# Reordered start and end of the S5 scan phase, GLU weight pieces brought forward, and an earlier norm in the last MLP

A Trainium2 kernel in raw Bass, reviewed for correctness before it was run.

## The reference

~~~python
import math
import jax, jax.numpy as jnp
from jax import lax
import numpy as np
D_MODEL = 2048
BATCH = 1
SEQ = 256
DEPTH = 2
CHUNK = 64
EPS = 1e-6
D_MIX = D_MODEL
D_LRU = D_MIX // 2
LRU_BLOCKS = 16
LRU_BLOCK = D_LRU // LRU_BLOCKS
CONV_WIDTH = 4
LRU_C = 8.0
HEAD_DIM = 64
N_Q_HEADS = (D_MIX - D_LRU) // HEAD_DIM
N_KV_HEADS = 2
Q_PER_KV = N_Q_HEADS // N_KV_HEADS
Q_DIM = N_Q_HEADS * HEAD_DIM
KV_DIM = N_KV_HEADS * HEAD_DIM
IN_COLS = 2 * D_LRU + Q_DIM + 2 * KV_DIM
WINDOW = 128
WINDOW_CHUNKS = WINDOW // CHUNK
S5_GROUP = 16
S5_GROUPS = D_MODEL // S5_GROUP
S5_STATE = 64
D_FF = 4 * D_MODEL
N_EVEN = (DEPTH + 1) // 2
N_ODD = DEPTH // 2
NEG_INF = -1e30
kernel_name = "hybrid_rglru_swa_sink_s5_trunk"
def rmsnorm(x, g):
    xf = x.astype(jnp.float32)
    y = xf * lax.rsqrt(jnp.mean(xf * xf, axis=-1, keepdims=True) + EPS) * g.astype(jnp.float32)
    return y.astype(x.dtype)
def _linear_combine(c1, c2):
    a1, b1 = c1
    a2, b2 = c2
    return a1 * a2, a2 * b1 + b2
def causal_depthwise_conv(x, w, b):
    L = x.shape[1]
    xp = jnp.pad(x, ((0, 0), (CONV_WIDTH - 1, 0), (0, 0)))
    y = b + xp[:, 0:L] * w[0]
    for k in range(1, CONV_WIDTH):
        y = y + xp[:, k:k + L] * w[k]
    return y
def rg_lru(x, w_a, b_a, w_x, b_x, lam):
    B_, L, _ = x.shape
    xf = x.astype(jnp.float32)
    xb = xf.reshape(B_, L, LRU_BLOCKS, LRU_BLOCK)
    r = jax.nn.sigmoid(jnp.einsum('blhi,hij->blhj', xb, w_a.astype(jnp.float32)).reshape(B_, L, D_LRU)
                       + b_a.astype(jnp.float32))
    i = jax.nn.sigmoid(jnp.einsum('blhi,hij->blhj', xb, w_x.astype(jnp.float32)).reshape(B_, L, D_LRU)
                       + b_x.astype(jnp.float32))
    log_a = -LRU_C * r * jax.nn.softplus(-lam.astype(jnp.float32))
    a = jnp.exp(log_a)
    u = jnp.sqrt(-jnp.expm1(2.0 * log_a)) * (i * xf)
    _, h = lax.associative_scan(_linear_combine, (a, u), axis=1)
    return h
def swa_sink_attention(q, k, v, q_gain, k_gain, sinks):
    B_, L = q.shape[:2]
    n_chunks = L // CHUNK
    q = rmsnorm(q.astype(jnp.float32), q_gain)
    k = rmsnorm(k.astype(jnp.float32), k_gain)
    v = v.astype(jnp.float32)
    qc = q.reshape(B_, n_chunks, CHUNK, N_KV_HEADS, Q_PER_KV, HEAD_DIM)
    def band(t):
        t = t.reshape(B_, n_chunks, CHUNK, N_KV_HEADS, HEAD_DIM)
        tp = jnp.pad(t, ((0, 0), (WINDOW_CHUNKS - 1, 0), (0, 0), (0, 0), (0, 0)))
        return jnp.concatenate([tp[:, s:s + n_chunks] for s in range(WINDOW_CHUNKS)], axis=2)
    kb, vb = band(k), band(v)
    chunk_idx = jnp.arange(n_chunks)[:, None]
    key_slot = jnp.arange(WINDOW_CHUNKS * CHUNK)[None, :] // CHUNK
    valid = chunk_idx >= (WINDOW_CHUNKS - 1 - key_slot)
    scores = jnp.einsum('bnqkgd,bnjkd->bnkgqj', qc, kb) * (HEAD_DIM ** -0.5)
    scores = jnp.where(valid[None, :, None, None, None, :], scores, NEG_INF)
    sink = sinks.astype(jnp.float32).reshape(N_KV_HEADS, Q_PER_KV)[None, None, :, :, None, None]
    m = jnp.maximum(jnp.max(scores, axis=-1, keepdims=True), sink)
    p = jnp.exp(scores - m)
    denom = jnp.sum(p, axis=-1, keepdims=True) + jnp.exp(sink - m)
    o = jnp.einsum('bnkgqj,bnjkd->bnqkgd', p / denom, vb)
    return o.reshape(B_, L, Q_DIM)
def s5_grouped(u, lam_re, lam_im, log_step, b_re, b_im, c_re, c_im, d_skip):
    B_, L, _ = u.shape
    uf = u.astype(jnp.float32).reshape(B_, L, S5_GROUPS, S5_GROUP)
    lam = lax.complex(lam_re.astype(jnp.float32), lam_im.astype(jnp.float32))
    step = jnp.exp(log_step.astype(jnp.float32))[:, None]
    lam_bar = jnp.exp(lam * step)
    b = lax.complex(b_re.astype(jnp.float32), b_im.astype(jnp.float32))
    b_bar = ((lam_bar - 1.0) / lam)[:, :, None] * b
    bu = jnp.einsum('blgh,gph->blgp', uf.astype(jnp.complex64), b_bar)
    a = jnp.broadcast_to(lam_bar, bu.shape)
    _, h = lax.associative_scan(_linear_combine, (a, bu), axis=1)
    c = lax.complex(c_re.astype(jnp.float32), c_im.astype(jnp.float32))
    y = jnp.real(jnp.einsum('blgp,ghp->blgh', h, c)) \
        + d_skip.astype(jnp.float32).reshape(S5_GROUPS, S5_GROUP) * uf
    return y.reshape(B_, L, D_MODEL)
def setup_inputs(seed: int = 0) -> dict:
    key = jax.random.key(seed)
    ks = jax.random.split(key, 32)
    f32 = jnp.float32
    nrm = lambda k, shape, s: jax.random.normal(k, shape, f32) * s
    x = jax.random.normal(ks[0], (BATCH, SEQ, D_MODEL), f32)
    mix_norm_e = 1.0 + nrm(ks[1], (N_EVEN, D_MODEL), 0.02)
    w_in_e = nrm(ks[2], (N_EVEN, D_MODEL, IN_COLS), D_MODEL ** -0.5)
    conv_w = nrm(ks[3], (N_EVEN, CONV_WIDTH, D_LRU), CONV_WIDTH ** -0.5)
    conv_b = nrm(ks[4], (N_EVEN, D_LRU), 0.01)
    lru_wa = nrm(ks[5], (N_EVEN, LRU_BLOCKS, LRU_BLOCK, LRU_BLOCK), LRU_BLOCK ** -0.5)
    lru_ba = nrm(ks[6], (N_EVEN, D_LRU), 0.01)
    lru_wx = nrm(ks[7], (N_EVEN, LRU_BLOCKS, LRU_BLOCK, LRU_BLOCK), LRU_BLOCK ** -0.5)
    lru_bx = nrm(ks[8], (N_EVEN, D_LRU), 0.01)
    a_pow = jax.random.uniform(ks[9], (N_EVEN, D_LRU), f32, 0.9, 0.999)
    s = a_pow ** (1.0 / LRU_C)
    lru_lambda = jnp.log(s) - jnp.log1p(-s)
    q_gain = 1.0 + nrm(ks[10], (N_EVEN, HEAD_DIM), 0.02)
    k_gain = 1.0 + nrm(ks[11], (N_EVEN, HEAD_DIM), 0.02)
    sinks = nrm(ks[12], (N_EVEN, N_Q_HEADS), 0.5)
    w_out_e = nrm(ks[13], (N_EVEN, D_MIX, D_MODEL), D_MIX ** -0.5)
    mix_norm_o = 1.0 + nrm(ks[14], (N_ODD, D_MODEL), 0.02)
    n_idx = jnp.broadcast_to(jnp.arange(S5_STATE, dtype=f32), (N_ODD, S5_GROUPS, S5_STATE))
    s5_lam_re = -0.5 + nrm(ks[15], (N_ODD, S5_GROUPS, S5_STATE), 0.01)
    s5_lam_im = jnp.pi * n_idx + nrm(ks[16], (N_ODD, S5_GROUPS, S5_STATE), 0.01)
    s5_log_step = jax.random.uniform(ks[17], (N_ODD, S5_GROUPS), f32, math.log(1e-3), math.log(1e-1))
    s5_b_re = nrm(ks[18], (N_ODD, S5_GROUPS, S5_STATE, S5_GROUP), (2 * S5_GROUP) ** -0.5)
    s5_b_im = nrm(ks[19], (N_ODD, S5_GROUPS, S5_STATE, S5_GROUP), (2 * S5_GROUP) ** -0.5)
    s5_c_re = nrm(ks[20], (N_ODD, S5_GROUPS, S5_GROUP, S5_STATE), 0.5)
    s5_c_im = nrm(ks[21], (N_ODD, S5_GROUPS, S5_GROUP, S5_STATE), 0.5)
    s5_d = nrm(ks[22], (N_ODD, D_MODEL), 1.0)
    w_glu = nrm(ks[23], (N_ODD, D_MODEL, 2 * D_MODEL), D_MODEL ** -0.5)
    ffn_norm = 1.0 + nrm(ks[24], (DEPTH, D_MODEL), 0.02)
    w_up = nrm(ks[25], (DEPTH, D_MODEL, D_FF), D_MODEL ** -0.5)
    w_down = nrm(ks[26], (DEPTH, D_FF, D_MODEL), D_FF ** -0.5)
    return {"x": x, "mix_norm_e": mix_norm_e, "w_in_e": w_in_e, "conv_w": conv_w, "conv_b": conv_b,
            "lru_wa": lru_wa, "lru_ba": lru_ba, "lru_wx": lru_wx, "lru_bx": lru_bx,
            "lru_lambda": lru_lambda, "q_gain": q_gain, "k_gain": k_gain, "sinks": sinks,
            "w_out_e": w_out_e, "mix_norm_o": mix_norm_o, "s5_lam_re": s5_lam_re,
            "s5_lam_im": s5_lam_im, "s5_log_step": s5_log_step, "s5_b_re": s5_b_re,
            "s5_b_im": s5_b_im, "s5_c_re": s5_c_re, "s5_c_im": s5_c_im, "s5_d": s5_d,
            "w_glu": w_glu, "ffn_norm": ffn_norm, "w_up": w_up, "w_down": w_down}
def reference(x, mix_norm_e, w_in_e, conv_w, conv_b, lru_wa, lru_ba, lru_wx, lru_bx, lru_lambda,
              q_gain, k_gain, sinks, w_out_e, mix_norm_o, s5_lam_re, s5_lam_im, s5_log_step,
              s5_b_re, s5_b_im, s5_c_re, s5_c_im, s5_d, w_glu, ffn_norm, w_up, w_down):
    B_, L, _ = x.shape
    split_at = [D_LRU, 2 * D_LRU, 2 * D_LRU + Q_DIM, 2 * D_LRU + Q_DIM + KV_DIM]
    for layer in range(DEPTH):
        j = layer // 2
        if layer % 2 == 0:
            h = rmsnorm(x, mix_norm_e[j])
            proj = h @ w_in_e[j]
            x_br, gate_br, q, k, v = jnp.split(proj, split_at, axis=-1)
            x_br = causal_depthwise_conv(x_br, conv_w[j], conv_b[j])
            y_lru = rg_lru(x_br, lru_wa[j], lru_ba[j], lru_wx[j], lru_bx[j], lru_lambda[j]) \
                * jax.nn.gelu(gate_br.astype(jnp.float32))
            y_att = swa_sink_attention(q.reshape(B_, L, N_Q_HEADS, HEAD_DIM),
                                       k.reshape(B_, L, N_KV_HEADS, HEAD_DIM),
                                       v.reshape(B_, L, N_KV_HEADS, HEAD_DIM),
                                       q_gain[j], k_gain[j], sinks[j])
            mixed = jnp.concatenate([y_lru, y_att], axis=-1).astype(x.dtype)
            x = x + mixed @ w_out_e[j]
        else:
            h = rmsnorm(x, mix_norm_o[j])
            y = s5_grouped(h, s5_lam_re[j], s5_lam_im[j], s5_log_step[j], s5_b_re[j], s5_b_im[j],
                           s5_c_re[j], s5_c_im[j], s5_d[j])
            g = jax.nn.gelu(y).astype(x.dtype) @ w_glu[j]
            val, gate = jnp.split(g, 2, axis=-1)
            x = x + val * jax.nn.sigmoid(gate)
        h = rmsnorm(x, ffn_norm[layer])
        x = x + jnp.square(jax.nn.relu(h @ w_up[layer])) @ w_down[layer]
    return x
_drawn_inputs = setup_inputs
def setup_inputs(seed=0):
    import zlib
    import numpy as np
    out = dict(_drawn_inputs(seed))
    spreads = {}
    factors = {'mix_norm_e': 6.058,
     'conv_b': 8.342,
     'lru_ba': 48.781,
     'lru_bx': 46.082,
     'q_gain': 8.0,
     'k_gain': 8.0,
     'sinks': 8.0,
     'mix_norm_o': 184.435,
     's5_lam_re': 200.0,
     'ffn_norm': 8.0}
    for name, (base, spread) in spreads.items():
        noise = np.random.default_rng([zlib.crc32(name.encode()), seed]).standard_normal(out[name].shape)
        drawn = base * np.exp(spread * noise) if base else spread * noise
        out[name] = __import__('jax').numpy.asarray(drawn.astype(out[name].dtype))
    for name, factor in factors.items():
        out[name] = (out[name] * factor).astype(out[name].dtype)
    return out
~~~

## The kernel before

This version passed the check below.

Parts that the change does not touch are left out, as marked.

~~~python
from contextlib import ExitStack, contextmanager
import math
import concourse.bass as bass
from concourse import mybir
F32 = mybir.dt.float32
F32R = mybir.dt.float32r
ACT = mybir.ActivationFunctionType
ALU = mybir.AluOpType
AX = mybir.AxisListType
P = 128
D = 2048
L = 256
KC = D // P
EPS = 1e-6
DL = D // 2
LC = DL // P
NKV = 2
NH = 2 * LC + NKV
HD = 64
CH = 64
NCH = L // CH
QKV0 = 2 * DL
LRU_C = 8.0
FF = 4 * D
QTR = FF // D
UK = 4
NU = KC // UK
TW = 2 * P
NT = 64
TPC = 4
SH = 16
CT = 4
NC4 = L // CT
NSLOT = 6
S_IN, S_OUT, S_DIR, S_COS, S_SIN, S_ALL = 0, 512, 1024, 1280, 1536, 2048
TWO_PI_INV = 1.0 / (2.0 * math.pi)
MAGIC = 1.5 * 2.0 ** 23
PI_HI = 6.28125
PI_MID = 0.0019350051879882812
PI_LO = 2.0 * math.pi - PI_HI - PI_MID
PI_CLAMP = 3.1415925
NP2 = 32 + NH
V_ALONE = 13
INPUTS_AHEAD = 6
P_Q = 0
P_KV = P_Q + 4
P_XB = P_KV + 1
P_GT = P_XB + 4
P_OUT = P_GT + 4
P_MLP0 = P_OUT + 8
P_GLU = P_MLP0 + 16 * QTR
P_MLP1 = P_GLU + 16
CROSSED = P_GLU
SLOT_SUM, SLOT_WIDE, SLOT_Q = 1, 4, 5
# ... lines 55 to 57 left out
N_PCOL = 120
C_BA, C_BX, C_LAM, C_QG, C_KG = 0, 8, 16, 24, 25
N_PCOL2 = 26
N_PAR = 20
class Tally:
# ... lines 63 to 67 left out
    def skip(self, n):
        self.count += n
        self.seen += n
    def inc(self, ins):
        ins.then_inc(self.sem, 1)
        self.skip(1)
    def wait(self, eng, n=1):
        self.skip(n)
        eng.wait_ge(self.sem, self.value)
# ... lines 77 to 90 left out
def trunk_kernel(nc, x, mix_norm_e, w_in_e, conv_w, conv_b, lru_wa, lru_ba, lru_wx, lru_bx, lru_lambda,
# ... lines 92 to 95 left out
    with ctx:
        def sb(name, shape, dt=F32, on=ctx):
            return on.enter_context(nc.sbuf_tensor(name, shape, dt))
        def sem(name):
            return ctx.enter_context(nc.semaphore(name))
        par_d = nc.dram_tensor("s5_params", (KC, P, S_ALL), F32, kind="Internal").ap()
        u_d = nc.dram_tensor("s5_u", (KC, P, L), F32, kind="Internal").ap()
        y_d = nc.dram_tensor("s5_y_d", (KC, P, L), F32, kind="Internal").ap()
# ... lines 104 to 188 left out
        ps = ctx.enter_context(nc.psum_tensor("ps", [P, 4, 512], F32))
        px = ctx.enter_context(nc.psum_tensor("px", [P, 4, 512], F32))
# ... lines 191 to 284 left out
        half_final = sem("half_final")
        x_turned = sem("x_turned")
        x_moved = sem("x_moved")
        x_glu = sem("x_glu")
        x_back = sem("x_back")
        xss_ready = sem("xss_ready")
        diag_ready = sem("diag_ready")
        rss_ready = sem("rss_ready")
        us_ready = sem("us_ready")
        s5_v = sem("s5_v")
        s5_rot = sem("s5_rot")
        s5_z = sem("s5_z")
        s5_rho = sem("s5_rho")
        s5_g = sem("s5_g")
        s5_p = sem("s5_p")
        s5_sum = sem("s5_sum")
        s5_y = sem("s5_y")
        s5_ge = sem("s5_ge")
        s5_hi = sem("s5_hi")
# ... lines 304 to 310 left out
        W = [s5w[:, k, :] for k in range(20)]
# ... lines 312 to 315 left out
        S = [ls[:, k, :] for k in range(6)]
# ... lines 317 to 324 left out
        def v_bank(c):
            bank = ps[:, 1] if c % 2 and c < V_ALONE else px[:, 0]
            return bank.rearrange("p (t k n) -> p t k n", t=TPC, k=2)
        def y_bank():
            return px[:, 2, 0:L].rearrange("p (t n) -> p t n", t=TPC)
        def rho_bank():
            return px[:, 1, :].rearrange("p (t k n) -> p t k n", t=TPC, k=2)
        def g_bank():
            return px[:, 3, :].rearrange("p (t k n) -> p t k n", t=TPC, k=2)
        GLU_PIECES = ((0, 0), (0, 1), (1, 0), (2, 0), (2, 1), (1, 1), (3, 0), (3, 1))
        def slot_of(c):
            n = c % NSLOT
            return slot[:, n, :] if n < 4 else slot_last[:, :] if n == 4 else slot_over_sums[:, :]
        def cos_of(c):
            return slot_of(c)[:, S_COS:S_SIN].rearrange("p (t n) -> p t n", t=TPC).unsqueeze(2)\
                .to_broadcast([P, TPC, 2, NC4])
        def sin_of(c):
            return slot_of(c)[:, S_SIN:S_ALL].rearrange("p (t k n) -> p t k n", t=TPC, k=2)
        root18 = pb[0:NH, 0].rearrange("p n q -> p (n q)")[:, 0:L]
# ... lines 344 to 346 left out
            b = 2 * ((P_OUT + p) % 2)
            return ps[:, b:b + 2, :] if p < 2 else px[:, 2 * (p - 2):2 * (p - 2) + 2, :]
        def squares_of(j, c):
            return pt[:, j % 2].rearrange("p n q -> p (n q)")[:, c * L:c * L + L]
        def wide_root(half):
            return px[:, half // 2, (half % 2) * L:(half % 2) * L + L]
        def operands_behind(j):
            return ((0, 1), (2, 3), (4, 5, 6), (7,))[j]
        def inputs_beside(c):
            return {0: (6,), 1: (7, 8), 2: (9,), 3: (10, 11), 4: (12,), 5: (13, 14), 6: (15,)}.get(c, ())
        def sum_bank(n):
            return px[:, 0 if n == 3 else 3, 0:L]
        def prepared_at(c):
            return 4 + 41 * c // 15
        def wide(t, s):
            return t[:, s].rearrange("p (k a) n -> p k (a n)", k=2)
        def glu_banks(j):
            return px if j % 2 else ps
        def glu_bank(j, w, h):
# ... lines 366 to 372 left out
        def gain(col):
            return pcol[:, bass.ds(col, 1)]
        def double_pairs(eng, n_pairs, body, *per_pair, first=0, last=0):
            for j in range(first):
                body(j, j % 2)
# ... lines 378 to 385 left out
        def _(sp):
            def load_pair(g, wide, row0, col0, turn=0):
                for s in range(NU):
                    if not (isinstance(g, int) and g == 0):
# ... lines 390 to 392 left out
            def load_block(g, src, row0, col0):
                for u in range(2 * NU):
                    sp.wait_ge(lo_split, (g - 1) * NU + (u + 1))
                    rows = src[bass.ds(row0 + u * 2 * P, 2 * P), bass.ds(col0, 512)]
                    sp.dma_start(wide(raw, u % NU), rows.rearrange("(c p) n -> p c n", p=P)).then_inc(landed[u % NU], 16)
            def load_mlp(g0, layer, quarters=QTR, blocks=False):
                with sp.Fori(0, quarters) as q:
                    with sp.Fori(0, 8) as j:
# ... lines 401 to 464 left out
            def load_glu(j, u):
                sp.wait_ge(lo_split, j * 4 * NU + (P_GLU * NU + u - NU + 1))
                rows = w_gl[u // 2 * 2 * P:u // 2 * 2 * P + 2 * P, bass.ds(j * 512 + u % 2 * D, 512)]
                sp.dma_start(wide(raw, u % NU), rows.rearrange("(c p) n -> p c n", p=P)).then_inc(landed[u % NU], 16)
# ... lines 469 to 473 left out
            for u in range(2 * NU):
                load_glu(0, u)
            sp.wait_ge(rss_ready, 1)
            load_rows(NSLOT - 1)
            load_rest(NSLOT - 1)
# ... lines 479 to 507 left out
        def _(pe):
# ... lines 509 to 522 left out
            def first_unit(u):
# ... lines 524 to 533 left out
                last.then_inc(unit_done, 1)
            def token_block(g, d, at, freed, by_halves=False):
                pe.wait_ge(pair_read, freed)
                def products(u, h):
                    for c in range(2):
# ... lines 539 to 547 left out
                    pe.wait_ge(lo_split, g * NU + (u + 1))
                    pe.wait_ge(a2_ready, at + (u + 1))
                    last = products(u, 0)
                    if not by_halves or u < NU:
                        products(u, 1).then_inc(unit_done, 1)
                if by_halves:
                    last.then_inc(half_done, 1)
                    for u in range(NU, 2 * NU):
                        products(u, 1).then_inc(unit_done, 1)
            def pair(g, d, A, ready=None, base=0, per_unit=0, turn=0, beside=None, freed=None):
                b = 2 * d
                if freed is not None:
                    pe.wait_ge(pair_read, freed)
                elif not (isinstance(g, int) and g < 2):
                    pe.wait_ge(pair_read, g - 1)
                for s in range(NU):
                    pe.wait_ge(lo_split, g * NU + (s + 1))
                    if ready is not None:
                        pe.wait_ge(ready, base + per_unit * (s + 1))
                    for t in range(2):
                        for c in range(UK):
                            n = s * UK + c
                            k = (n + turn * UK) % KC
                            cols = slice(t * P, t * P + P)
                            mm(ps[:, b + t, :], Wh[:, s, c, cols], A[:, k, :], start=(n == 0), stop=False)
                            last = mm(ps[:, b + t, 0:L], Wl[:, s, c, cols], A[:, k, 0:L], start=False, stop=(n == KC - 1))
                    last.then_inc(unit_done, 1)
                    if beside:
                        beside(s)
# ... lines 577 to 591 left out
            def channel_sum(n):
                pe.wait_ge(squared, 8 * n - (n > 3))
                mm(sum_bank(n), ones[:, :], ss[:, 0], start=True, stop=False)
                mm(sum_bank(n), ones[:, :], ss[:, 1], start=False, stop=True).then_inc(rms_sum, 1)
            def parameters():
                pe.wait_ge(gain_ready, 1)
# ... lines 598 to 774 left out
            def mlp(g0, a1_at, a1_unit, a2_at, norm, hook):
                def up(j, d, q=0, quarter0=True):
                    pair(q * 16 + j + g0, (g0 + d) % 2, A1, a1_ready, a1_at, a1_unit)
                    if quarter0 and isinstance(j, int) and j == 0:
# ... lines 779 to 786 left out
                        down(j, j % 2, q)
                        hook(q * 16 + 8 + j)
                for j in range(8):
                    up(j, j % 2, QTR - 1, False)
                for j in range(7):
                    down(j, j % 2, QTR - 1)
                halved_pair((QTR - 1) * 16 + 7 + (g0 + 8), (g0 + 7) % 2, A2)
            mlp(P_MLP0, 8, 2, 16, 2, prepare)
            def s5_in(c):
                pe.wait_ge(us_ready, c + 1)
                pe.wait_ge(rows_loaded[c % NSLOT], 16 * (c // NSLOT + 1))
                if c == 1:
                    pe.wait_ge(pair_read, P_GLU)
                if 2 <= c < V_ALONE:
                    pe.wait_ge(s5_rot, c - 1)
                if c >= V_ALONE:
                    pe.wait_ge(s5_rot, c)
                for t in range(TPC):
                    for k in range(2):
# ... lines 806 to 811 left out
            def s5_out(c):
# ... lines 813 to 826 left out
                last.then_inc(s5_y, 1)
            def position_sum(squares, first, last):
                for j in range(CT):
                    done = mm(sum_bank(3)[:, 0:NC4], comb[:, (CT - j) % CT:(CT - j) % CT + P], squares[:, j::CT],
# ... lines 831 to 837 left out
            pe.wait_ge(last_squares, 2)
            position_sum(cross[:, (P_GLU - 1) % 2, 1], False, True).then_inc(rms_sum, 1)
            pe.wait_ge(rms_var, 3)
            def glu_products(j, u, h):
# ... lines 842 to 850 left out
                return last
            def glu_piece(n):
                u, h = GLU_PIECES[n]
                if n == 0:
                    pe.wait_ge(pair_read, P_GLU)
                if (u, h) == (1, 1):
                    pe.wait_ge(s5_rot, V_ALONE - 1)
                if h == 0:
                    pe.wait_ge(lo_split, P_GLU * NU + u + 1)
                    pe.wait_ge(a2_ready, 48 + 2 * (u // 2 + 1))
                last = glu_products(0, u, h)
                if h == 1 and u != 2:
                    last.then_inc(unit_done, 2 if u == 1 else 1)
            def turn_x(j):
# ... lines 865 to 868 left out
                last.then_inc(x_turned, 1)
            def turn_back(j, banks):
                pe.wait_ge(x_glu, 2 * j + 2)
                for c in range(4):
# ... lines 873 to 875 left out
                    if c % 2:
                        last.then_inc(x_back, 1)
            def glu_block(j, first):
                if j:
                    pe.wait_ge(x_moved, j)
                    pe.wait_ge(a1_ready, 16 + 2 * (j - 1))
                    pe.wait_ge(pair_read, P_GLU + 4 * (j - 1))
                for u in range(first, 4 * NU):
                    pe.wait_ge(lo_split, (P_GLU + 4 * j) * NU + u + 1)
                    if j == 0:
                        pe.wait_ge(a2_ready, 48 + 2 * (u // 2 + 1))
# ... lines 887 to 893 left out
            s5_in(1)
            for c in range(1, KC):
                if c + 1 < KC:
                    s5_in(c + 1)
                if c >= 2:
                    s5_out(c - 2)
                if c >= 8:
                    glu_piece(c - 8)
            s5_out(KC - 2)
            s5_out(KC - 1)
            glu_block(0, 4)
            for j in range(1, 4):
                glu_block(j, 0)
            def token_mlp(g0, a1_at, a1_unit, a2_at, norm):
                def frame_sum():
                    pe.wait_ge(diag_ready, 2)
                    for a in range(2):
                        last = mm(sum_bank(norm)[:, bass.ts(a, P)], ones[:, :], sq[:, a, 0:P], start=True, stop=True)
                    last.then_inc(rms_sum, 1)
                for q in range(QTR):
                    for j in range(8):
                        g = q * 16 + j + g0
                        freed = g - 1
                        if j == 0:
                            freed = g - 2 if q else g0 - 4
                        if q == 0 and j == 1:
                            freed = g0 - 4
                        pair(g, g % 2, A1, a1_ready, a1_at, a1_unit, freed=freed,
                             beside=(lambda s: turn_back(3, px) if s == 1 else None) if q == 0 and j == 0 else None)
                        if q == 0 and j == 0:
                            frame_sum()
                    for b in range(4):
                        g = q * 16 + (g0 + 8 + 2 * b)
                        token_block(g, block_banks(g0, b), q * 8 + a2_at, g - 2 if b else g - 1,
                                    by_halves=q == QTR - 1 and b == 3)
            token_mlp(P_MLP1, 16, 2, 64, 4)
        @block.scalar
        def _(act):
            fn = nc.scalar.activation
            act.dma_start(prow[0:KC, :], mix_norm_e[0].rearrange("(c p) -> c p", p=P)).then_inc(gain_loaded, 16)
# ... lines 934 to 940 left out
            def split(g, s):
                act.wait_ge(landed[s], (g + 1) * 16)
                if not (isinstance(g, int) and g == 0):
                    act.wait_ge(unit_done, (g - 1) * NU + (s + 1))
                fn(Wh[:, s], raw[:, s], ACT.Copy).then_inc(hi_split, 1)
            def cross_terms(d, banks=None):
                banks = ps[:, 2 * d:2 * d + 2, :] if banks is None else banks
                fn(cross[:, d], banks[:, :, L:2 * L], ACT.Copy).then_inc(crossed, 1)
            def pair(g, d, nxt=True, before=None, beside=None, late=0):
                if nxt:
                    for s in range(NU - late):
# ... lines 952 to 958 left out
                for s in range(NU - late, NU):
                    split(g + 1, s)
            def rms():
                act.preload_act_table(ACT.Sqrt)
                var.wait(act)
                root.inc(fn(rs[:, :], nv[:, :], ACT.Sqrt))
            def operand_from_x(j, col):
                xf.wait(act)
                for c in range(2):
                    last = fn(A1[:, bass.ds(j * 2 + c, 1), 0:L], xT[:, bass.ds(j * 2 + c, 1), :], ACT.Copy,
# ... lines 969 to 1034 left out
            def beside(n):
                if n == SLOT_SUM:
                    act.wait_ge(qk_var, 1)
                    fn(root18[:, :], nv[0:NH, :], ACT.Sqrt).then_inc(qk_root, 1)
                if n == SLOT_Q:
                    act.wait_ge(kd_ready, 1)
# ... lines 1041 to 1064 left out
            def decay_root(h):
                act.wait_ge(lru_m2, h + 1)
                fn(lt[:, 4 * h:4 * h + 4], lt[:, 4 * h:4 * h + 4], ACT.Sqrt).then_inc(lru_m, 1)
            def lru_high(h):
                act.wait_ge(lru_u, LC)
# ... lines 1070 to 1094 left out
            for j in range(4):
                pair(P_OUT + 4 + j, (P_OUT + j) % 2, before=lambda: act.wait_ge(x_final, j + 3))
                for i in operands_behind(j):
                    operand_from_x(i, G_FF0)
            def half_cross_terms(d, n):
                act.wait_ge(half_done, n)
                fn(cross[:, d, 0], ps[:, 2 * d, L:2 * L], ACT.Copy).then_inc(half_crossed, 1)
            def rest_cross_terms(g, d):
                act.wait_ge(unit_done, (g + 1) * NU)
                fn(cross[:, d, 1], ps[:, 2 * d + 1, L:2 * L], ACT.Copy).then_inc(crossed, 1)
            def mlp(g0, hook, last_hook):
                def up(j, d, q=0, quarter0=True, beside=None):
                    pair(q * 16 + j + g0, (g0 + d) % 2, beside=beside,
                         before=rms if quarter0 and isinstance(j, int) and j == 0 else None)
                    hid.wait(act)
                    c = (g0 + d) % 2
                    hi.inc(fn(A2[:, bass.ds(j * 2, 2), 0:L], cross[:, c], ACT.Copy))
# ... lines 1112 to 1150 left out
            def scaled_input(j, s):
                if j >= 1 and s == 2:
                    i, b = j - 1, (j - 1) % 2
                    xf.wait(act)
                    if i == 0:
                        act.wait_ge(kd_stored, 16)
# ... lines 1157 to 1174 left out
            def s5_gelu(c):
# ... lines 1176 to 1178 left out
                fn(yb[:, c % 2], y_bank(), ACT.Gelu_apprx_tanh).then_inc(s5_ge, 1)
            def s5_high(c):
                act.wait_ge(y_loaded[c % 4], 16 * (c // 4 + 1))
                fn(A2[:, c, 0:L].rearrange("p (n j) -> p n j", j=CT), yt[:, c % 4, :].rearrange("p (j n) -> p n j", j=CT),
                   ACT.Copy).then_inc(s5_hi, 1)
            var.wait(act)
            root.inc(fn(rss[:, :], nv[:, 0:NC4], ACT.Sqrt))
            split(P_GLU, 2)
            split(P_GLU, 3)
            act.preload_act_table(ACT.Gelu_apprx_tanh)
            s5_decay(0)
            s5_decay(1)
            for c in range(KC):
                if c + 2 < KC:
                    s5_decay(c + 2)
                s5_gelu(c)
                if c >= 3:
                    s5_high(c - 3)
                if c in (10, 14):
                    split(P_GLU + 1, (c - 10) // 4)
            s5_high(KC - 3)
            split(P_GLU + 1, 2)
            s5_high(KC - 2)
            split(P_GLU + 1, 3)
            s5_high(KC - 1)
            act.preload_act_table(ACT.Sigmoid)
            def glu_split(u):
                split(P_GLU + u // NU, u % NU)
            def move_x(j):
                act.wait_ge(x_turned, j + 1)
                if j == 0:
                    act.wait_ge(a2_ready, 64)
                fn(xin[:, :, bass.ts(j, 512)], other_banks(j)[:, 2:4, :], ACT.Copy).then_inc(x_moved, 1)
            def frame_squares(j):
# ... lines 1213 to 1226 left out
            def glu_gates(j):
                act.wait_ge(unit_done, (P_GLU + 4 * j + 4) * NU)
                if j:
                    act.wait_ge(x_glu, 2 * j)
# ... lines 1231 to 1237 left out
                    if j and u == 7:
                        frame_squares(j - 1)
                    if j and u == 9:
                        operand_back(j - 1, other_banks(j))
                    if u == (11 if j else 17):
                        move_x(j)
            def token_mlp(g0):
                def up(j, d, q=0):
                    first = isinstance(q, int) and q == 0 and isinstance(j, int) and j == 0
                    pair(q * 16 + j + g0, (g0 + d) % 2, before=rms if first else None,
                         beside=last_operand if first else None)
                    hid.wait(act)
                    c = (g0 + d) % 2
                    hi.inc(fn(A2[:, bass.ds(j * 2, 2), 0:L], cross[:, c], ACT.Copy))
                def last_operand(s):
                    if s == 0:
                        frame_squares(3)
                    if s == 1:
                        operand_back(3, px)
                def downs(q, n=8):
                    for j in range(n):
                        for s in range(NU):
                            split(q * 16 + (g0 + 9 + j), s)
                double_pairs(act, 8, up, (hi, 2), (hid, 2), first=2)
                downs(0)
                with trips(act, QTR - 2, (hi, 8), (hid, 8)) as q:
                    double_pairs(act, 8, lambda j, d: up(j, d, q + 1), (hi, 2), (hid, 2))
                    downs(q + 1)
                double_pairs(act, 8, lambda j, d: up(j, d, QTR - 1), (hi, 2), (hid, 2))
# ... lines 1267 to 1269 left out
        def _(dve):
# ... lines 1271 to 1279 left out
            def split(g, s):
                dve.wait_ge(hi_split, g * NU + (s + 1))
                tt(Wl[:, s], raw[:, s], Wh[:, s].bitcast(F32), ALU.subtract).then_inc(lo_split, 1)
            def parameters():
                dve.wait_ge(par_t, 1)
# ... lines 1285 to 1297 left out
            for i in range(KC // 2):
                hi.wait(dve)
                dve.wait_ge(x_copied, i + 1)
                src = px[:, i % 3, :].rearrange("p (c t) -> p c t", c=2)
# ... lines 1302 to 1309 left out
            def inv_root(v, r, w, done=None):
# ... lines 1311 to 1316 left out
                else:
                    tt(r, r, w, ALU.mult).then_inc(done, 1)
            def rms():
                sums.wait(dve)
                ts(nv[:, :], sum_bank(sums.value), 1.0 / D, EPS, ALU.mult, ALU.add).then_inc(rms_var, 1)
                root.wait(dve)
                inv_root(nv[:, :], rs[:, :], nw[:, :])
            rs2 = rs[:, :].unsqueeze(1).to_broadcast([P, 2, L])
            def pair(g, d, nxt=True, before=None, beside=None, dest=None, late=0, after=None):
                if nxt:
                    for s in range(NU - late):
# ... lines 1328 to 1332 left out
                evict(g, d, dest, after=after)
            def evict(g, d, dest=None, banks=None, after=None):
                dve.wait_ge(crossed, g + 1 if after is None else after)
                banks = ps[:, 2 * d:2 * d + 2, :] if banks is None else banks
                tt(cross[:, d] if dest is None else dest, banks[:, :, 0:L], cross[:, d], ALU.add).then_inc(pair_read, 1)
# ... lines 1338 to 1344 left out
            def operand_from_x(j, col):
                hi.wait(dve)
                for c in range(2):
                    k = bass.ds(j + c, 1)
# ... lines 1349 to 1432 left out
            def beside(n):
                if n == SLOT_SUM:
                    dve.wait_ge(qk_sum, 5)
                    ts(nv[0:NH, :], px[0:NH, 3, L:2 * L], 1.0 / HD, EPS, ALU.mult, ALU.add).then_inc(qk_var, 1)
                    dve.wait_ge(v_t, 1)
                    nc.vector.tensor_copy(vw[:, :, :], px[:, 2, 0:3 * P].rearrange("p (w n) -> p w n", w=3))\
# ... lines 1439 to 1500 left out
            def lru_low(h):
                for c in range(4 * h, 4 * h + 4):
                    hi.wait(dve)
                    tt(A2[:, c, L:2 * L], gT[:, c], A2[:, c, 0:L].bitcast(F32), ALU.subtract).then_inc(a2_ready, 1)
            last_gate()
# ... lines 1506 to 1529 left out
            for j in range(4):
# ... lines 1531 to 1533 left out
                for i in operands_behind(j):
                    operand_from_x(2 * i, G_FF0)
            def up(g0, j, d, q=0, quarter0=True, beside=None, after=None):
                c = (g0 + d) % 2
                pair(q * 16 + j + g0, c, beside=beside, after=after,
                     before=rms if quarter0 and isinstance(j, int) and j == 0 else None)
                link(tt(cross[:, c], cross[:, c], rs2, ALU.mult))
                stt(cross[:, c], cross[:, c], 0.0, cross[:, c], ALU.max, ALU.mult).then_inc(hid_ready, 1)
                hi.wait(dve)
                k = bass.ds(j * 2, 2)
                tt(A2[:, k, L:2 * L], cross[:, c], A2[:, k, 0:L].bitcast(F32), ALU.subtract).then_inc(a2_ready, 1)
            def mlp(g0, hook):
# ... lines 1546 to 1549 left out
                def halved_down(j, d):
# ... lines 1551 to 1554 left out
                    for h in range(2):
                        xs = xT[:, 2 * j + h, :]
                        dve.wait_ge(crossed if h else half_crossed, g + 1 if h else 1)
                        tt(cross[:, c, h], ps[:, 2 * c + h, 0:L], cross[:, c, h], ALU.add).then_inc(pair_read if h else half_read, 1)
                        dve.wait_ge(pair_read if h else half_read, g + 1 if h else 1)
                        tt(xs, xs, cross[:, c, h], ALU.add).then_inc(x_final if h else half_final, 1)
# ... lines 1561 to 1570 left out
            def operand_back(j, banks):
                for c in range(4):
                    if c % 2 == 0:
                        hi.wait(dve)
                    k = 4 * j + c
                    last = stt(A1[:, k, L:2 * L], banks[:, c // 2, c % 2 * L:c % 2 * L + L], gain(G_FF1 + k),
                               A1[:, k, 0:L].bitcast(F32), ALU.mult, ALU.subtract)
                    if c % 2:
                        last.then_inc(a1_ready, 1)
            def token_mlp(g0):
                def last_operand(s):
                    if s == 1:
                        operand_back(3, px)
                    if s == 2:
                        dve.wait_ge(xss_ready, 8)
                        link(nc.vector.tensor_reduce(xsq[:, :], xss.rearrange("p b h -> p h b"), AX.X, ALU.add))
                        for h in range(2):
                            ts(sq[:, h, 0:P], ident[:, :], xsq[:, h:h + 1], None, ALU.mult).then_inc(diag_ready, 1)
                def token_up(j, d, q=0):
                    first = isinstance(q, int) and q == 0 and isinstance(j, int) and j == 0
                    up(g0, j, d, q, isinstance(q, int) and q == 0, after=q * 8 + j + (CROSSED + 1),
                       beside=last_operand if first else None)
                def block_read(b, h, q):
                    to = xin[:, h, bass.ts(b, 512)]
                    tt(to, ps[:, block_banks(g0, b) + h, :], to, ALU.add).then_inc(pair_read, 1)
                def downs(q):
                    for b in range(4):
                        g = q * 16 + (g0 + 8 + 2 * b)
                        last = isinstance(q, int) and q == QTR - 1 and b == 3
                        for u in range(NU if last else 2 * NU):
# ... lines 1601 to 1619 left out
                        to = kx[:, c].rearrange("p (b t h) -> p b t h", b=2, t=2)
                        diagonal = kd1[:, c % 2].rearrange("p (b t) h -> p b t h", b=2)
                        link(tt(to, win_bank()[:, :, :, 0:SH], diagonal, ALU.add))
                        tt(to, win_bank()[:, :, :, SH + 2 * HD:2 * SH + 2 * HD], to, ALU.add).then_inc(kx_ready, 1)
            mlp(P_MLP0, prepare)
            sums.wait(dve)
            ts(nv[:, 0:NC4], sum_bank(3)[:, 0:NC4], 1.0 / D, EPS, ALU.mult, ALU.add).then_inc(rms_var, 1)
            root.wait(dve)
            inv_root(nv[:, 0:NC4], rss[:, :], nw[:, 0:NC4], done=rss_ready)
            split(P_GLU, 2)
            split(P_GLU, 3)
            def s5_rotate(c):
                dve.wait_ge(s5_v, c + 1)
                dve.wait_ge(rest_loaded[c % NSLOT], 16 * (c // NSLOT + 1))
                if c >= 2:
                    dve.wait_ge(s5_z, c - 1)
                tt(ab[:, c % 2, 0], v_bank(c), cos_of(c), ALU.mult)
                tt(ab[:, c % 2, 1], v_bank(c), sin_of(c), ALU.mult).then_inc(s5_rot, 1)
            def s5_scan(c):
                dve.wait_ge(s5_z, c + 1)
# ... lines 1640 to 1643 left out
                                             0.0, ALU.mult, ALU.add).then_inc(s5_g, 1)
                dve.wait_ge(s5_g, c + 1)
                if c >= 2:
                    dve.wait_ge(s5_y, c - 1)
                tt(pp[:, c % 2, 0, :, :, 1:NC4 + 1], g_bank(), cos_of(c), ALU.mult)
                tt(pp[:, c % 2, 1, :, :, 1:NC4 + 1], g_bank(), sin_of(c), ALU.mult).then_inc(s5_p, 1)
            s5_rotate(0)
            dve.wait_ge(pp_zero, 1)
            for c in range(KC):
                if c + 1 < KC:
                    s5_rotate(c + 1)
                s5_scan(c)
            for s in range(NU):
                split(P_GLU + 1, s)
            def glu_split(u):
                split(P_GLU + u // NU, u % NU)
            def glu_read(j):
                for h in range(2):
                    gate.wait(dve)
                    if h == 0:
                        dve.wait_ge(x_moved, j + 1)
                    tt(gate_half(h), glu_bank(j, 0, h), gate_half(h), ALU.mult).then_inc(pair_read, 2)
                    dve.wait_ge(pair_read, P_GLU + 4 * j + 2 * h + 2)
                    to = xin[:, h, bass.ts(j, 512)]
                    tt(to, to, gate_half(h), ALU.add).then_inc(x_glu, 1)
# ... lines 1669 to 1677 left out
        def _(pool):
# ... lines 1679 to 1842 left out
            for i in range(KC // 2):
                xf.wait(pool)
                add_squares(xT[:, 2 * i:2 * i + 2, :])
                if i == 5:
# ... lines 1847 to 1875 left out
            def b_powers(c):
# ... lines 1877 to 1888 left out
                tt(kd1[:, c % 2], idm[:, :].unsqueeze(1).to_broadcast([P, TPC, SH]),
                   dcol[:, steps_of(c)].unsqueeze(2).to_broadcast([P, TPC, SH]), ALU.mult).then_inc(kd1_ready, 1)
            def turns(c):
                if c >= 2:
# ... lines 1893 to 1916 left out
            for g in range(2):
                own = slice(64 * g, 64 * g + 64)
                nc.gpsimd.tensor_copy(cti[own, :, :, SH:SH + HD].rearrange("p b t n -> p (b t) n"),
                                      ident[own, own].unsqueeze(1).to_broadcast([64, 2 * TPC, HD])).then_inc(cti_ident, 1)
            pool.wait_ge(cti_ident, 2)
            b_powers(0)
# ... lines 1923 to 1945 left out
            nc.gpsimd.memset(pp[:, :, :, :, :, 0:1], 0.0).then_inc(pp_zero, 1)
            def input_rows(i):
                b = i % 2
                pool.wait_ge(u_stored[b], 16 * (i // 2 + 1))
                if i >= 2:
                    pool.wait_ge(u_loaded[b], 16 * (i // 2))
                pool.dma_start(us[:, 2 * i:2 * i + 2].rearrange("p c t n -> p (c t) n"),
                               u_d[2 * i:2 * i + 2].rearrange("c (t q) (j n) -> (q j) (c t) n", t=TPC, j=CT))\
                    .then_inc(u_loaded[b], 16)
            pool.wait_ge(rms_sum, 2)
            xf.skip(8 * (QTR - 1))
            zero_squares()
            for i in range(KC // 2 - 1):
                xf.wait(pool)
                add_squares(xT[:, 2 * i:2 * i + 2, :])
                if i >= 1:
                    input_rows(i - 1)
            xf.skip(1)
            input_rows(KC // 2 - 2)
            input_rows(KC // 2 - 1)
            def s5_input(c):
                i = c // 2
                pool.wait_ge(u_loaded[i % 2], 16 * (i // 2 + 1))
                tt(us[:, c], us[:, c], rss[:, :].unsqueeze(1).to_broadcast([P, TPC, NC4]), ALU.mult).then_inc(us_ready, 1)
            def s5_turned(c):
                pool.wait_ge(s5_rot, c + 1)
                if c >= 2:
                    pool.wait_ge(s5_g, c - 1)
                tt(zb[:, c % 2], ab[:, c % 2, 0], ab[:, c % 2, 1, :, ::-1, :], ALU.subtract).then_inc(s5_z, 1)
            def s5_unturned(c):
                pool.wait_ge(s5_p, c + 1)
                both = pp[:, c % 2, :, :, :, 1:NC4 + 1]
                tt(both[:, 0], both[:, 0], both[:, 1, :, ::-1, :], ALU.add).then_inc(s5_sum, 1)
            def s5_low(c):
                pool.wait_ge(s5_hi, c + 1)
                by_frames = lambda v: v.rearrange("p (n j) -> p n j", j=CT)
                tt(by_frames(A2[:, c, L:2 * L]), yt[:, c % 4, :].rearrange("p (j n) -> p n j", j=CT),
                   by_frames(A2[:, c, 0:L].bitcast(F32)), ALU.subtract).then_inc(a2_ready, 1)
            pool.wait_ge(rss_ready, 1)
            for c in range(INPUTS_AHEAD):
                s5_input(c)
            for c in range(KC):
                s5_turned(c)
                if c >= 1:
                    s5_unturned(c - 1)
                for i in inputs_beside(c):
                    s5_input(i)
                if 6 <= c < KC - 2:
                    s5_low(c - 6)
            s5_unturned(KC - 1)
            for c in range(KC - 8, KC):
                s5_low(c)
_INS = ["x", "mix_norm_e", "w_in_e", "conv_w", "conv_b", "lru_wa", "lru_ba", "lru_wx", "lru_bx", "lru_lambda",
        "q_gain", "k_gain", "sinks", "w_out_e", "mix_norm_o", "s5_lam_re", "s5_lam_im", "s5_log_step",
        "s5_b_re", "s5_b_im", "s5_c_re", "s5_c_im", "s5_d", "w_glu", "ffn_norm", "w_up", "w_down"]
_OUTS = [((1, L, D), "float32")]
def kernel(**inputs):
# ... lines 2003 to 2008 left out
    for name in _INS:
        a = _np.ascontiguousarray(inputs[name])
        arrays[f"in_{name}_dram"] = a
        args.append(nc.dram_tensor(f"in_{name}_dram", a.shape, _mybir.dt.from_np(a.dtype), kind="ExternalInput").ap())
    for i, (shape, dtype) in enumerate(_OUTS):
        dt = _mybir.dt.from_np(_np.dtype(dtype))
        args.append(nc.dram_tensor(f"out_{i}_dram", shape, dt, kind="ExternalOutput").ap())
# ... lines 2016 to 2020 left out
~~~

## The change

The change shortens the places where the tensor engine waits around the S5 layer. The first S5 input is scaled on VectorE, so the scan starts sooner, and GpSimd scales the others closer to their use. One more GLU unit is multiplied while the scan finishes, with the weight splits moved to suit. In the last MLP the frame sum and its reciprocal root move inside the first pair, and a few later pairs issue their opening products in another order.

~~~diff
--- before.py
+++ after.py
@@ -40,9 +40,9 @@
 PI_LO = 2.0 * math.pi - PI_HI - PI_MID
 PI_CLAMP = 3.1415925
 NP2 = 32 + NH
 V_ALONE = 13
-INPUTS_AHEAD = 6
+INPUTS_AHEAD = 3
 P_Q = 0
 P_KV = P_Q + 4
 P_XB = P_KV + 1
 P_GT = P_XB + 4
@@ -290,8 +290,9 @@
         xss_ready = sem("xss_ready")
         diag_ready = sem("diag_ready")
         rss_ready = sem("rss_ready")
         us_ready = sem("us_ready")
+        us_first = sem("us_first")
         s5_v = sem("s5_v")
         s5_rot = sem("s5_rot")
         s5_z = sem("s5_z")
         s5_rho = sem("s5_rho")
@@ -330,9 +331,9 @@
         def rho_bank():
             return px[:, 1, :].rearrange("p (t k n) -> p t k n", t=TPC, k=2)
         def g_bank():
             return px[:, 3, :].rearrange("p (t k n) -> p t k n", t=TPC, k=2)
-        GLU_PIECES = ((0, 0), (0, 1), (1, 0), (2, 0), (2, 1), (1, 1), (3, 0), (3, 1))
+        GLU_PIECES = ((0, 0), (0, 1), (1, 0), (2, 0), (2, 1), (1, 1), (3, 0), (3, 1), (4, 0), (4, 1))
         def slot_of(c):
             n = c % NSLOT
             return slot[:, n, :] if n < 4 else slot_last[:, :] if n == 4 else slot_over_sums[:, :]
         def cos_of(c):
@@ -352,9 +353,9 @@
             return px[:, half // 2, (half % 2) * L:(half % 2) * L + L]
         def operands_behind(j):
             return ((0, 1), (2, 3), (4, 5, 6), (7,))[j]
         def inputs_beside(c):
-            return {0: (6,), 1: (7, 8), 2: (9,), 3: (10, 11), 4: (12,), 5: (13, 14), 6: (15,)}.get(c, ())
+            return {0: (3, 4), 1: (5,), 2: (6, 7), 3: (8,), 4: (9, 10), 5: (11,)}.get(c, (c + 6,) if c < KC - 6 else ())
         def sum_bank(n):
             return px[:, 0 if n == 3 else 3, 0:L]
         def prepared_at(c):
             return 4 + 41 * c // 15
@@ -553,9 +554,18 @@
                 if by_halves:
                     last.then_inc(half_done, 1)
                     for u in range(NU, 2 * NU):
                         products(u, 1).then_inc(unit_done, 1)
-            def pair(g, d, A, ready=None, base=0, per_unit=0, turn=0, beside=None, freed=None):
+            def opening(form, b, A):
+                order = {1: ((0, 0), (0, 1), (1, 1), (1, 0), (2, 0), (2, 1), (3, 0), (3, 1)),
+                         2: ((0, 0), (1, 0), (0, 1), (1, 1), (2, 0), (2, 1), (3, 0), (3, 1)),
+                         3: ((0, 0), (0, 1), (1, 0), (2, 0), (1, 1), (2, 1), (3, 0), (3, 1))}[form]
+                for c, low in order:
+                    if low:
+                        mm(ps[:, b, 0:L], Wl[:, 0, c, 0:P], A[:, c, 0:L], start=False, stop=False)
+                    else:
+                        mm(ps[:, b, :], Wh[:, 0, c, 0:P], A[:, c, :], start=(c == 0), stop=False)
+            def pair(g, d, A, ready=None, base=0, per_unit=0, turn=0, beside=None, freed=None, form=None):
                 b = 2 * d
                 if freed is not None:
                     pe.wait_ge(pair_read, freed)
                 elif not (isinstance(g, int) and g < 2):
@@ -563,9 +573,11 @@
                 for s in range(NU):
                     pe.wait_ge(lo_split, g * NU + (s + 1))
                     if ready is not None:
                         pe.wait_ge(ready, base + per_unit * (s + 1))
-                    for t in range(2):
+                    if form and s == 0:
+                        opening(form, b, A)
+                    for t in range(1 if form and s == 0 else 0, 2):
                         for c in range(UK):
                             n = s * UK + c
                             k = (n + turn * UK) % KC
                             cols = slice(t * P, t * P + P)
@@ -792,9 +804,12 @@
                     down(j, j % 2, QTR - 1)
                 halved_pair((QTR - 1) * 16 + 7 + (g0 + 8), (g0 + 7) % 2, A2)
             mlp(P_MLP0, 8, 2, 16, 2, prepare)
             def s5_in(c):
-                pe.wait_ge(us_ready, c + 1)
+                if c == 0:
+                    pe.wait_ge(us_first, 1)
+                else:
+                    pe.wait_ge(us_ready, c)
                 pe.wait_ge(rows_loaded[c % NSLOT], 16 * (c // NSLOT + 1))
                 if c == 1:
                     pe.wait_ge(pair_read, P_GLU)
                 if 2 <= c < V_ALONE:
@@ -899,18 +914,25 @@
                     s5_out(c - 2)
                 if c >= 8:
                     glu_piece(c - 8)
             s5_out(KC - 2)
+            glu_piece(8)
             s5_out(KC - 1)
-            glu_block(0, 4)
+            glu_piece(9)
+            glu_block(0, 5)
             for j in range(1, 4):
                 glu_block(j, 0)
             def token_mlp(g0, a1_at, a1_unit, a2_at, norm):
                 def frame_sum():
                     pe.wait_ge(diag_ready, 2)
                     for a in range(2):
                         last = mm(sum_bank(norm)[:, bass.ts(a, P)], ones[:, :], sq[:, a, 0:P], start=True, stop=True)
                     last.then_inc(rms_sum, 1)
+                def last_block(s):
+                    if s == 1:
+                        turn_back(3, px)
+                    if s == 2:
+                        frame_sum()
                 for q in range(QTR):
                     for j in range(8):
                         g = q * 16 + j + g0
                         freed = g - 1
@@ -918,11 +940,10 @@
                             freed = g - 2 if q else g0 - 4
                         if q == 0 and j == 1:
                             freed = g0 - 4
                         pair(g, g % 2, A1, a1_ready, a1_at, a1_unit, freed=freed,
-                             beside=(lambda s: turn_back(3, px) if s == 1 else None) if q == 0 and j == 0 else None)
-                        if q == 0 and j == 0:
-                            frame_sum()
+                             beside=last_block if q == 0 and j == 0 else None,
+                             form=j if q and 1 <= j <= 3 else None)
                     for b in range(4):
                         g = q * 16 + (g0 + 8 + 2 * b)
                         token_block(g, block_banks(g0, b), q * 8 + a2_at, g - 2 if b else g - 1,
                                     by_halves=q == QTR - 1 and b == 3)
@@ -1190,18 +1211,20 @@
             s5_decay(1)
             for c in range(KC):
                 if c + 2 < KC:
                     s5_decay(c + 2)
+                if c == KC - 2:
+                    split(P_GLU + 1, 1)
+                    split(P_GLU + 1, 2)
+                if c == KC - 1:
+                    split(P_GLU + 1, 3)
                 s5_gelu(c)
                 if c >= 3:
                     s5_high(c - 3)
-                if c in (10, 14):
-                    split(P_GLU + 1, (c - 10) // 4)
-            s5_high(KC - 3)
-            split(P_GLU + 1, 2)
-            s5_high(KC - 2)
-            split(P_GLU + 1, 3)
-            s5_high(KC - 1)
+                if c == 10:
+                    split(P_GLU + 1, 0)
+            for c in range(KC - 3, KC):
+                s5_high(c)
             act.preload_act_table(ACT.Sigmoid)
             def glu_split(u):
                 split(P_GLU + u // NU, u % NU)
             def move_x(j):
@@ -1243,18 +1266,21 @@
                         move_x(j)
             def token_mlp(g0):
                 def up(j, d, q=0):
                     first = isinstance(q, int) and q == 0 and isinstance(j, int) and j == 0
-                    pair(q * 16 + j + g0, (g0 + d) % 2, before=rms if first else None,
-                         beside=last_operand if first else None)
+                    pair(q * 16 + j + g0, (g0 + d) % 2, beside=last_operand if first else None)
                     hid.wait(act)
                     c = (g0 + d) % 2
                     hi.inc(fn(A2[:, bass.ds(j * 2, 2), 0:L], cross[:, c], ACT.Copy))
                 def last_operand(s):
                     if s == 0:
                         frame_squares(3)
+                        act.preload_act_table(ACT.Sqrt)
                     if s == 1:
                         operand_back(3, px)
+                    if s == 2:
+                        var.wait(act)
+                        root.inc(fn(rs[:, :], nv[:, :], ACT.Sqrt))
                 def downs(q, n=8):
                     for j in range(n):
                         for s in range(NU):
                             split(q * 16 + (g0 + 9 + j), s)
@@ -1581,15 +1607,17 @@
                 def last_operand(s):
                     if s == 1:
                         operand_back(3, px)
                     if s == 2:
+                        rms()
+                    if s == 0:
                         dve.wait_ge(xss_ready, 8)
                         link(nc.vector.tensor_reduce(xsq[:, :], xss.rearrange("p b h -> p h b"), AX.X, ALU.add))
                         for h in range(2):
                             ts(sq[:, h, 0:P], ident[:, :], xsq[:, h:h + 1], None, ALU.mult).then_inc(diag_ready, 1)
                 def token_up(j, d, q=0):
                     first = isinstance(q, int) and q == 0 and isinstance(j, int) and j == 0
-                    up(g0, j, d, q, isinstance(q, int) and q == 0, after=q * 8 + j + (CROSSED + 1),
+                    up(g0, j, d, q, False, after=q * 8 + j + (CROSSED + 1),
                        beside=last_operand if first else None)
                 def block_read(b, h, q):
                     to = xin[:, h, bass.ts(b, 512)]
                     tt(to, ps[:, block_banks(g0, b) + h, :], to, ALU.add).then_inc(pair_read, 1)
@@ -1625,10 +1653,12 @@
             sums.wait(dve)
             ts(nv[:, 0:NC4], sum_bank(3)[:, 0:NC4], 1.0 / D, EPS, ALU.mult, ALU.add).then_inc(rms_var, 1)
             root.wait(dve)
             inv_root(nv[:, 0:NC4], rss[:, :], nw[:, 0:NC4], done=rss_ready)
+            dve.wait_ge(rss_ready, 1)
+            dve.wait_ge(u_loaded[0], 16)
+            tt(us[:, 0], us[:, 0], rss[:, :].unsqueeze(1).to_broadcast([P, TPC, NC4]), ALU.mult).then_inc(us_first, 1)
             split(P_GLU, 2)
-            split(P_GLU, 3)
             def s5_rotate(c):
                 dve.wait_ge(s5_v, c + 1)
                 dve.wait_ge(rest_loaded[c % NSLOT], 16 * (c // NSLOT + 1))
                 if c >= 2:
@@ -1649,8 +1679,10 @@
                 tt(pp[:, c % 2, 1, :, :, 1:NC4 + 1], g_bank(), sin_of(c), ALU.mult).then_inc(s5_p, 1)
             s5_rotate(0)
             dve.wait_ge(pp_zero, 1)
             for c in range(KC):
+                if c == 1:
+                    split(P_GLU, 3)
                 if c + 1 < KC:
                     s5_rotate(c + 1)
                 s5_scan(c)
             for s in range(NU):
@@ -1961,9 +1993,8 @@
                 if i >= 1:
                     input_rows(i - 1)
             xf.skip(1)
             input_rows(KC // 2 - 2)
-            input_rows(KC // 2 - 1)
             def s5_input(c):
                 i = c // 2
                 pool.wait_ge(u_loaded[i % 2], 16 * (i // 2 + 1))
                 tt(us[:, c], us[:, c], rss[:, :].unsqueeze(1).to_broadcast([P, TPC, NC4]), ALU.mult).then_inc(us_ready, 1)
@@ -1981,10 +2012,11 @@
                 by_frames = lambda v: v.rearrange("p (n j) -> p n j", j=CT)
                 tt(by_frames(A2[:, c, L:2 * L]), yt[:, c % 4, :].rearrange("p (j n) -> p n j", j=CT),
                    by_frames(A2[:, c, 0:L].bitcast(F32)), ALU.subtract).then_inc(a2_ready, 1)
             pool.wait_ge(rss_ready, 1)
-            for c in range(INPUTS_AHEAD):
+            for c in range(1, INPUTS_AHEAD):
                 s5_input(c)
+            input_rows(KC // 2 - 1)
             for c in range(KC):
                 s5_turned(c)
                 if c >= 1:
                     s5_unturned(c - 1)
~~~

## The check

The check is the build for the chip, then a run in the instruction-level simulator with its race detector on. The run must end, and the outputs must be finite and agree with the reference within bounds. The ways it can end:

A. it passes
B. a data race: two accesses to the same memory (SBUF, PSUM or DRAM) that nothing orders, a PSUM bank conflict among them
C. a semaphore race: a wait that different increments can meet, or an increment or clear that is not ordered with a wait and can change what the wait sees
D. deadlock or hang: instructions wait on each other for ever, whether the build finds the cycle, the simulator stops, or the run times out
E. NaN or inf turns up in an output or on the way
F. wrong values: finite, but they differ from the reference by more than the check allows
G. a read of memory that was never written or still holds another tile's data, or an access out of bounds
H. the build refuses the kernel: no space, an operand or instruction that the hardware rules do not allow, or a check of the builder such as low-precision accumulation
I. the chip stops the program with an error

## The review, before the run

**S5 inputs.** GpSimd now scales inputs 1 and 2 first. `inputs_beside` then gives 3–4, 5, 6–7, 8, 9–10, 11 at c=0..5 and 12..15 at c=6..9. Each of 1..15 occurs once and in order, so `us_ready` equals c after `s5_input(c)`, which matches `pe.wait_ge(us_ready, c)`.

Input 0 is scaled by VectorE after `dve.wait_ge(rss_ready, 1)` and `dve.wait_ge(u_loaded[0], 16)`. Only the first load can bring `u_loaded[0]` to 16, because `input_rows(2)` waits for that value before issuing. `us_first` then releases `s5_in(0)`.

`s5_in(0)` writes `px[:, 0]`, the bank of `sum_bank(3)`. VectorE read that bank before `rms_var`, `root` and `us_first`, so the order holds.

There is no cycle through the later inputs. VectorE trip k needs input k+1. GpSimd supplies it by its trip k, which needs no VectorE trip later than k-1.

**Late `input_rows(7)`.** It still waits for `u_stored[1]` and for `u_loaded[1]` at 48. `s5_input(14)` and `s5_input(15)` wait for 64. The u stores preceded the rss phase before, and nothing shown changes that.

**Late `split(P_GLU, 3)`.** This is the place that deserves the least trust. `load_glu(0, 7)` on SP waits for it, and SP loads slot 5 only afterwards. VectorE reaches the split after `s5_rotate(0)`, `s5_rotate(1)` and `s5_scan(0)`, which use slots 0 and 1. Only `load_rows(NSLOT - 1)` and its rest stand behind the GLU loads in the visible code. The earlier slots must therefore be loaded in lines left out above them. If so, no cycle exists. The split order, and so the `lo_split` count, stays sequential.

**GLU pieces 8 and 9.**
- Piece (4,0) needs `lo_split` at P_GLU*NU+5, from VectorE after `s5_scan(15)`. That scan needs `s5_y` at 14, which is `s5_out(13)`, already issued.
- Its `a2_ready` of 54 needs `s5_low(5)`, at GpSimd trip 11.
- `unit_done` rises by 1, 2, 1, 1, which makes five units, and `glu_block(0, 5)` continues from there.
- Block 0 accumulates in `ps`. `v_bank` left `ps[:, 1]` after c=11, and piece (1,1) already waits for rotation 12.

**ScalarE splits.** `split(P_GLU + 1, 1)` and `(…, 2)` need two and three units, both present after piece 5 at PE trip 13. `split(P_GLU + 1, 3)` needs four, after piece 7 at trip 15. Both pieces precede `s5_out(14)`, so gelu 14 and 15 are not held in a circle. VectorE needs only split 0, done at ScalarE trip 10, to release piece 8.

**Norm in the last MLP.**
- VectorE builds the diagonals at s=0 after `xss_ready` reaches 8, and ScalarE's `frame_squares(3)` is also at s=0.
- PE runs `turn_back(3, px)` after unit 1 and `frame_sum` after unit 2. VectorE and ScalarE finish the root at s=2, apparently after their own splits.
- Unit 3 needs `a1_ready` at 24, from `operand_back(3)` at s=1, so it does not wait on the root.
- `frame_sum` writes `px[:, 3]`. The GLU readers of that bank finished before `x_glu` reached 8, for which `turn_back` waits. `operand_back` reads `px[:, 0]` and `px[:, 1]`.
- `rms()` runs once, since `token_up` passes False. The Sqrt table is loaded after `frame_squares(3)`. Only Copy follows before the root, and the Trainium skill (ScalarE: Activation LUTs) lists copy in every set.

**`opening`.** Each form lists all eight products once and begins with (0,0), the only one with `start`. The PSUM page of the Trainium skill says a later matmul adds where the bit is set, so order matters only to rounding. `last` still comes from t=1.

**Build.** The change adds one semaphore and no buffer. The operands have the shapes and dtypes used before.

Remaining doubts are an unseen wait on `us_ready` at 16, which would hang, and unseen aliasing of `sq`.

A 82%, B 5%, C 2%, D 6%, E 1%, F 2%, G 1%, H 1%, I 0%

Forecast: A

## The result

The version passed the check. It also gave the right result on a Trainium2 chip.

## Which parts matter

Each of these was run through the same check:

- the change without its part at lines 796 to 924 (from `pe.wait_ge(us_ready, c + 1)`) of the kernel before: failed with a data race ("RaceCondition: Single-core race (core 0) / READ(us) without proper synchronization with prior op WRITE(us) which is DVE instruction #830, but this READ is only synchronized with DVE instructions through #829. / Prior Instruction I-18026 : DVE TensorTensor wait:S[u_loaded0]>=16 out=[dt.float32@us_set:[[4096, 128], [1, 256]]] in=[dt.float32@us_set:[[4096, 128], [1, 256]], dt.float32@rss_set:[[64, 128], [0, 4], [1, 64]]] op=AluOpType.mult  update:S[us_first]++1")
- the change without its part at lines 1629 to 1987 (from `split(P_GLU, 2)`) of the kernel before: deadlocked ("DeadlockException: Deadlock detected! / simulate(): machine quiescent with 17 timeline(s) still parked — deadlock: /   core 0 I-15290: parked on SemWait { wait: SyncWait { sync_type: semaphore, id: 231, ant_name: Some("s5_g"), wait_mode: sem_ge_imm, wait_value: Some(1), wait_reg: None }, receive_overhead_ns: 8 }")

## Why

**The new hand-off for input 0.** VectorE now writes `us[:, 0]` and ends with `.then_inc(us_first, 1)`. The tensor engine's `s5_in` waits `pe.wait_ge(us_first, 1)` at c == 0 and `pe.wait_ge(us_ready, c)` otherwise. GpSimd scales only 1 to 15, in rising order, so `us_ready` stands at c once input c is scaled.

The two runs with a part left out bear on this pair.

- With the tensor engine's side reverted, the old `pe.wait_ge(us_ready, c + 1)` asks for 1 at c = 0. GpSimd's `s5_input(1)` now supplies that 1, and it says nothing about VectorE's write. The detector reported the read of `us` against the DVE TensorTensor that updates `S[us_first]++1`. It found the read ordered only "through #829" when the write is "#830". GpSimd waited on `rss_ready`, which `inv_root` raises just before that write, so this fits. The old count would also ask for 16 at c = 15 where only 15 increments exist; the race came first.
- With the VectorE and GpSimd side reverted, nothing raises `us_first`. The name is new in the change, so the left-out lines cannot raise it either. The increment would stand after `inv_root(... done=rss_ready)` and before `s5_rotate(0)`. Without it `s5_in(0)` never starts, and `s5_rotate(0)` parks on `s5_v`. `s5_scan(0)`, which comes later in VectorE's order and raises `s5_g`, is never reached. The tool named a waiter on `s5_g` at 1, which fits, but its engine cannot be told from the printed lines.

**VectorE's operands.** `dve.wait_ge(u_loaded[0], 16)` can be met only by the first load, since `input_rows(2)` waits for that same 16 before it issues. `dve.wait_ge(rss_ready, 1)` orders VectorE's read of `rss` after its own write. Leaving either wait out was not run.

**The moved `split(P_GLU, 3)`.** On the sync engine `load_glu(0, 7)` waits for this split, and `load_rows(NSLOT - 1)` comes after it, filling slot 5. On VectorE the split stands at trip c == 1, before `s5_rotate(2)`. `s5_rotate(5)` is issued at trip 4 and needs `s5_in(5)`, which reads slot 5. Had the split been placed at trip 5 or later, VectorE would have waited at `s5_rotate(5)` for rows held behind the split itself. Not run.

**GLU pieces 8 and 9.** Piece 8 waits for VectorE's first split after its loop, hence after `s5_scan(15)`. That scan needs `s5_y` at 14, from `s5_out(13)`, issued in the tensor engine's last loop trip and so before piece 8. `unit_done` rises by 1, 2, 1 and 1 over the pieces, five units, and `glu_block(0, 5)` goes on from unit 5. Keeping `glu_block(0, 4)` would have counted and added unit 4 twice; not run.

**ScalarE's splits.** Before gelu 14 the splits need three units, present after piece 5 at tensor-engine trip 13. Before gelu 15 the split needs four, present after piece 7 at trip 15. `s5_out(14)` comes later, so no circle forms.

**The norm.** `frame_sum` waits `diag_ready` 2, raised in VectorE's s == 0 step. The next unit waits `a1_ready` 24, raised by `operand_back(3, px)` at s == 1, ahead of `rms()` at s == 2. The tensor engine therefore never waits on the root inside that pair.

**The opening orders.** Each form lists the eight products once and begins with (0, 0), the only one with `start`.

**What is not settled.** Both runs fail at the `us` hand-off. The splits, pieces, norm and opening orders rest on the full pass and on reading. Several waits lie in left-out lines.

## On a chip

A simulator pass with its race detector covers the ordering as that simulator models it and leaves open behaviour of the silicon outside that model; no general list of such differences is shown. For this version the reported right result on a Trainium2 chip narrows that gap for correctness, as far as the chip run goes; it does not show every timing. The speed the change aims at is not shown anywhere.

## The review in hindsight

The forecast was right. The deciding step was the count of inputs: "Each of 1..15 occurs once and in order, so `us_ready` equals c after `s5_input(c)`", together with the note that `us_first` releases `s5_in(0)`. The two runs with a part left out break exactly there, one side of the hand-off at a time.

The review gave least trust to the late `split(P_GLU, 3)`. It cleared it by listing what VectorE passes before the split, on the condition that left-out lines load the earlier slots. The pass bears that out, though no run isolates it. One of its two closing doubts, an unseen wait on `us_ready` at 16, is closed as well: only 15 increments remain, and the run ended. The other, unseen aliasing of `sq`, rests on the full pass.

No real flaw decides anything. It did not say how the old wait would have failed at c = 0, where the count of 1 would have come from input 1 instead of input 0.

## What to carry to other kernels

When one item of a counted series moves to another engine, change the producer, the consumer's wait for that item and all later counts together. An old count can be met by a different item, and the runs here show both halves: a race with the old wait, a deadlock with the increment missing. Give the moved item its own semaphore, then recount the rest against the highest wait.
